# A change to a kernel

A Trainium2 kernel in raw Bass. Each change is traced through the code before it is run; then its result is given, and at the end why.

## The inputs

From the reference program:

~~~python
D_MODEL = 1024
BATCH = 1
SEQ = 512
DEPTH = 2
DEC_BATCH = 8
DEC_SEQ = 1
PAST_LEN = 512
PAGE_SIZE = 128
N_MIXERS = 2
N_HEADS = 16
HEAD_DIM = D_MODEL // N_HEADS
D_FF = 2816
CONV_WIDTH = 31
D_PLE = 256
Q_BLOCK = 128
RMS_EPS = 1e-6
LN_EPS = 1e-5
LOGIT_BIAS_INIT = -7.0
N_ATTN_LAYERS = (DEPTH + 1) // 2
N_CONV_LAYERS = DEPTH // 2
kernel_name = "stickbreaking_conformer_macaron_step"
~~~

The reference program's inputs, by name, type and shape:

~~~text
x_prompt: float32 [1, 512, 1024]
x_sample: float32 [8, 1, 1024]
cache_k: float32 [1, 40, 128, 16, 64]
cache_v: float32 [1, 40, 128, 16, 64]
state_conv: float32 [1, 8, 30, 1024]
page_table: int32 [8, 4]
p_prompt: float32 [2, 1, 512, 256]
p_sample: float32 [2, 8, 1, 256]
norm_ffn1: float32 [2, 1024]
ffn1_wg: float32 [2, 1024, 2816]
ffn1_wu: float32 [2, 1024, 2816]
ffn1_wd: float32 [2, 2816, 1024]
norm_mix: float32 [2, 1024]
attn_w_qkv: float32 [1, 1024, 3072]
attn_q_norm: float32 [1, 64]
attn_k_norm: float32 [1, 64]
attn_logit_bias: float32 [1, 16]
attn_w_o: float32 [1, 1024, 1024]
conv_w_in: float32 [1, 1024, 2048]
conv_w_dw: float32 [1, 31, 1024]
conv_b_dw: float32 [1, 1024]
conv_ln_g: float32 [1, 1024]
conv_ln_b: float32 [1, 1024]
conv_w_out: float32 [1, 1024, 1024]
norm_ffn2: float32 [2, 1024]
ffn2_wg: float32 [2, 1024, 2816]
ffn2_wu: float32 [2, 1024, 2816]
ffn2_wd: float32 [2, 2816, 1024]
norm_ple: float32 [2, 1024]
ple_w_gate: float32 [2, 1024, 1024]
ple_w_proj: float32 [2, 256, 1024]
~~~

## The kernel

This version passes the check below. Parts that the changes do not touch are left out, as marked.

~~~python
from contextlib import ExitStack
import concourse.bass as bass
from concourse import mybir
F32 = mybir.dt.float32
F32R = mybir.dt.float32r
BF16 = mybir.dt.bfloat16
I32 = mybir.dt.int32
ACT = mybir.ActivationFunctionType
ALU = mybir.AluOpType
AX = mybir.AxisListType
ds = bass.ds
P = 128
D = 1024
KD = D // P
# ... lines 15 to 42 left out
def build(nc, io):
    ctx = ExitStack()
    with ctx:
# ... lines 46 to 56 left out
        sumsq = sb("sumsq", [P, T])
# ... lines 58 to 158 left out
        y_sum_ok = sem("y_sum_ok")
# ... lines 160 to 1283 left out
        y_ok = sem("y_ok")
# ... lines 1285 to 1301 left out
            n0 = C["slab"]
            def both(k):
                for c in range(2):
                    src = io["conv_w_in"][0].rearrange("(k p) f -> p k f", p=P)[:, :, ds(c * D + k * P, P)]
                    load_slab(sp, n0 + 2 * k + c, c, src, KD)
            def shifted(k):
                sp.wait_ge(g_ok, 2 * k + 1)
                if k >= 2:
                    sp.wait_ge(taps_mm, k - 1)
                sp.dma_start(g_rows[k % 2], g_pad[:, k % 2, :]).then_inc(g_rows_in, 16)
                sp.wait_ge(g_rows_in, 16 * k + 16)
                for j in range(4):
                    sp.dma_start(g4[j * Q:(j + 1) * Q, k % 2, :, :],
                                 g_rows[k % 2].rearrange("(g c) t -> c g t", g=4)[:, :, j:j + GW]).then_inc(g4_in[k % 2], 16)
            def diag_back(k):
                sp.dma_start(diag4[:, k, :, :, :].rearrange("p g i c -> p (g i c)"), diag_rows[k]).then_inc(diag4_in[k], 16)
            both(0)
            both(1)
            sp.wait_ge(slab_used, n0)
            sp.wait_ge(diag_rows_in, 16 * KD)
            diag_back(0)
            diag_back(1)
            sp.dma_start(st_rows[:, :, :], io["state_conv"][0].rearrange("(a b) w f -> a (b w) f", a=2).rearrange(
                "a r f -> r a f")).then_inc(state_in, 16)
            both(2)
            shifted(0)
            sp.wait_ge(state_in, 16)
            for b in range(NS // 2):
                rows = st_rows[b * PAD + 1:(b + 1) * PAD, :, :]
                out = io["new_conv_sample"][0].rearrange("(a b) w f -> b w a f", a=2)
                both(b + 3)
                diag_back(b + 2)
                sp.dma_start(out[b, 0:PAD - 1, :, :], rows).then_inc(conv_out, 16)
                shifted(b + 1)
            both(KD - 1)
            for k in range(KD - 3, KD):
                if k < KD - 1:
                    diag_back(k + 1)
                shifted(k)
        def conv_tail_sp(sp):
            sp.wait_ge(tail_ok, 1)
            sp.dma_start(io["new_conv_prompt"][0, 0], cv_tok[0:PAD, :]).then_inc(conv_out, 16)
            sp.dma_start(io["new_conv_sample"][0, :, PAD - 1, :], cv_tok[PAD:, :]).then_inc(conv_out, 16)
        def conv_pe(pe):
            n0, t0 = C["slab"], C["tile"]
            def tile(k, c, wait_h=False):
                pe.wait_ge(slab_lo, n0 + 2 * k + c + 1)
                pe.wait_ge(evac, t0 + 2 * k + c - 1)
                wait_k = (lambda k: pe.wait_ge(h_lo_ok, C["xt"] - KD + k + 1)) if wait_h else None
                products(pe, slot(c), c, 0, range(KD), h_hi, h_lo, 0, True, True, wait_k).then_inc(slab_used, 1)
            def taps_pe(k):
                pe.wait_ge(g4_in[k % 2], 64 * (k // 2 + 1))
                pe.wait_ge(diag4_in[k], 16)
                if k < 2:
                    pe.wait_ge(state_ok, 3)
                else:
                    pe.wait_ge(y_ok, k - 1)
                for i in range(GROUPS):
                    for g in range(4):
                        ins = pe.matmul(ps[g * Q:(g + 1) * Q, 3, k % 2, :], diag4[:, k, g, i, :],
                                        g4[:, k % 2, g, 4 * i:4 * i + TP], start=i == 0, stop=i == GROUPS - 1)
                ins.then_inc(taps_mm, 1)
            def across(s, src, first=True, last=True):
                for b in range(2):
                    ins = pe.matmul(slot(s)[:, b, :], ones[:, :], src[:, b * HALF:(b + 1) * HALF], start=first, stop=last)
                if last:
                    ins.then_inc(ln_mm, 1)
            tile(0, 0, True)
            pe.wait_ge(evac, t0)
            stat_pe(pe, C)
            tile(0, 1)
            tile(1, 0)
            pe.wait_ge(state_in, 16)
            R = 4 * PAD
            for s in range(2):
                if s:
                    pe.wait_ge(rms_ok, C["norm"] + 1)
                for k in range(s * 4, s * 4 + 4):
                    for a in range(2):
                        ins = pe.transpose(ps[:, 2 + s, k // 2 % 2, (k % 2) * 2 * R + a * R:(k % 2) * 2 * R + (a + 1) * R],
# ... lines 1382 to 1404 stand in the diff
            across(2, y[:, KD - 1, :], False, True)
            pe.wait_ge(ysq_ok, KD)
            across(1, square[:, (KD - 1) % 2, :], False, True)
        CO = at["mixout", 1]
        def conv_out_sp(sp):
            w = io["conv_w_out"][0]
            for s in range(4):
                sp.wait_ge(slab_lo, CO["slab"] + s - 1)
                sp.dma_start(w_raw[:, s % 2, 0:D].rearrange("p (k c) -> p k c", k=2),
                             w.rearrange("(k p) f -> p k f", p=P)[:, 2 * s:2 * s + 2, 0:4 * P]).then_inc(slab_in[s % 2], 16)
            for m in range(4, KD):
                load_slab(sp, CO["slab"] + m, m % 2, slab_src(w, m), KD)
        def conv_out_pe(pe):
            n0, t0 = CO["slab"], CO["tile"]
            pe.wait_ge(tail_ok, 1)
            def add(s, kk, m):
                return products(pe, slot(m), s % 2, (kk * 4 + m) * P, range(1), c_hi, c_lo, 2 * s + kk,
                                s == 0 and kk == 0, s == 3 and kk == 1)
            for s in range(3):
                pe.wait_ge(slab_lo, n0 + s + 1)
                for kk in range(2):
                    pe.wait_ge(c_lo_ok, 2 * s + kk + 1)
                    for m in range(4):
                        ins = add(s, kk, m)
                ins.then_inc(slab_used, 1)
            pe.wait_ge(slab_lo, n0 + 4)
            pe.wait_ge(c_lo_ok, KD)
            for m in range(4):
                for kk in range(2):
                    ins = add(3, kk, m)
                ins.then_inc(early_mm if m < 3 else slab_used, 1)
            for m in range(4, KD):
                pe.wait_ge(slab_lo, n0 + m + 1)
                pe.wait_ge(evac, t0 + (m - 3 if m < 6 else m - 1))
                products(pe, slot(m % 2), m % 2, 0, range(KD), c_hi, c_lo, 0, True, True).then_inc(slab_used, 1)
        def conv_out_act(act):
            n0 = CO["slab"]
            def post(m):
                x_post_act(act, CO, 1, 2, m, m % 2)
            for m in range(2, 5):
                split_hi(act, n0 + m, (n0 + m) // 2, m % 2)
            post(0)
            post(1)
            split_hi(act, n0 + 5, (n0 + 5) // 2, 1)
            post(2)
            post(3)
            for m in range(6, KD):
                split_hi(act, n0 + m, (n0 + m) // 2, m % 2)
                post(m - 2)
        def conv_out_dve(dve):
            n0 = CO["slab"]
            def add(m):
                if m < 3:
                    dve.wait_ge(early_mm, m + 1)
                else:
                    dve.wait_ge(slab_used, n0 + m + 1)
                s = m if m < 4 else m % 2
                xm = halves(x[:, m, :])
                dve.tensor_tensor(xm, slot(s), xm, ALU.add).then_inc(evac, 1)
            for m in range(2, 5):
                split_lo(dve, n0 + m, m % 2)
            add(0)
            add(1)
            x_post_dve(dve, CO, 1, 2, 0)
            add(2)
            x_post_dve(dve, CO, 1, 2, 1)
            add(3)
            split_lo(dve, n0 + 5, 1)
            x_post_dve(dve, CO, 1, 2, 2)
            x_post_dve(dve, CO, 1, 2, 3)
            for m in range(6, KD):
# ... lines 1476 to 1482 stand in the diff
                split_hi(act, n0 + j, n0 // 2, j)
                prev(j)
            def sigmoid(k):
                act.wait_ge(evac, C["tile"] + 2 * k + 2)
                act.activation(s_act[:, :], s_gate[:, :], ACT.Sigmoid).then_inc(act_fn, 1)
            for j in range(2):
                split_hi(act, n0 + 2 + j, n0 // 2 + 1, j)
                if j == 0:
                    stat_act(act, C)
            def squared(k):
                act.wait_ge(dev_ok, k + 1)
                if k >= 2:
                    act.wait_ge(d_sum_ok, k - 1)
                act.activation(square[:, k % 2, :], dev[:, :], ACT.Square).then_inc(ysq_ok, 1)
            sigmoid(0)
            for k in range(1, KD):
                if k < KD - 1:
                    for j in range(2):
                        split_hi(act, n0 + 2 * k + 2 + j, n0 // 2 + k + 1, j)
# ... lines 1502 to 1513 stand in the diff
            act.activation(s_gate[:, :], s_gate[:, :], ACT.Ln, bias=eps[:, 1:2]).then_inc(var_ok, 1)
            act.wait_ge(var_ok, 1)
            act.activation(s_up[:, :], s_gate[:, :], ACT.Exp, scale=-0.5).then_inc(var_ok, 1)
            for k in range(KD):
                act.wait_ge(yn_ok, k + 1)
                act.activation(y[:, k, :], y[:, k, :], ACT.Silu, scale=gains[:, 9 * KD + k:9 * KD + k + 1],
                               bias=gains[:, 10 * KD + k:10 * KD + k + 1]).then_inc(c_fn, 1)
                act.wait_ge(c_fn, k + 1)
                act.activation(c_hi[:, k, :], y[:, k, :], ACT.Copy).then_inc(c_hi_ok, 1)
        def conv_dve(dve, prev_evac, prev_lo):
            n0, t0 = C["slab"], C["tile"]
            for j in range(2):
                prev_evac(j)
                split_lo(dve, n0 + j, j)
                prev_lo(j)
            dve.memset(g_pad[:, :, 0:PAD], 0.0).then_inc(state_ok, 1)
            dve.wait_ge(rms_ok, C["norm"] + 1)
            def state():
                for s in range(2):
                    dve.wait_ge(state_mm, s + 1)
                    for b in range(2):
                        ins = dve.tensor_copy(st[:, s * 4 + b * 2:s * 4 + b * 2 + 2, :, :],
                                              ps[:, 2 + s, b, 0:2 * NS * PAD].rearrange("p (k b w) -> p k b w", k=2, b=NS))
                    ins.then_inc(state_ok, 1)
            def state_sum():
                dve.wait_ge(state_ok, 3)
                dve.tensor_tensor(st[:, :, :, :], st[:, :, :, :],
                                  taps[:, 0:PAD * KD].rearrange("p (w k) -> p k w", k=KD).unsqueeze(2).broadcast_to(
                                      [P, KD, NS, PAD]), ALU.mult).then_inc(st_prod, 1)
                dve.wait_ge(st_prod, 1)
                dve.tensor_reduce(y[:, :, TP:T], st[:, :, :, :], AX.X, ALU.add).then_inc(ys_ok, 1)
                dve.wait_ge(ys_ok, 1)
                dve.tensor_tensor(y[:, :, TP:T], y[:, :, TP:T], gains[:, 8 * KD:9 * KD].unsqueeze(2).broadcast_to(
                    [P, KD, NS]), ALU.add).then_inc(ys_ok, 1)
            def tap(w, k):
                return taps[:, w * KD + k:w * KD + k + 1]
            def gated(k):
                dve.wait_ge(act_fn, C["fn"] + k + 1)
                if k >= 2:
                    dve.wait_ge(g_rows_in, 16 * (k - 1))
                dve.tensor_tensor(g_pad[:, k % 2, PAD:PAD + TP], s_up[:, 0:TP], s_act[:, 0:TP], ALU.mult).then_inc(g_ok, 1)
                dve.tensor_tensor(g_last[:, k, :], s_up[:, TP - PAD:T], s_act[:, TP - PAD:T], ALU.mult).then_inc(g_ok, 1)
            def deviation(k):
                dve.wait_ge(mean_4_ok, 1)
                dve.wait_ge(y_ok, k + 1)
                if k:
                    dve.wait_ge(ysq_ok, k)
                dve.tensor_tensor(dev[:, :], y[:, k, :], mean_4[:, :], ALU.subtract).then_inc(dev_ok, 1)
            def own_taps(k):
                o0 = (TAPS - TAPS_PE) * k
                for i, w in enumerate(range(TAPS_PE, TAPS)):
                    acc = (own_a, own_b)[i % 2][:, k % 2, :]
# ... lines 1566 to 1571 stand in the diff
                        dve.wait_ge(own_ok, o0 + i - 1)
                        ins = dve.scalar_tensor_tensor(acc, src, tap(w, k), acc, ALU.mult, ALU.add)
                    ins.then_inc(own_ok, 1)
            def finish(k):
                o1 = (TAPS - TAPS_PE) * (k + 1)
                dve.wait_ge(taps_mm, k + 1)
                dve.wait_ge(own_ok, o1 - 1)
                dve.tensor_tensor(own_b[:, k % 2, :], own_b[:, k % 2, :], ps[:, 3, k % 2, :], ALU.add).then_inc(sum_ok, 1)
                dve.wait_ge(g_ok, 2 * k + 2)
                dve.wait_ge(ys_ok, 2)
                dve.scalar_tensor_tensor(y[:, k, TP:T], g_last[:, k, PAD:], tap(PAD, k), y[:, k, TP:T], ALU.mult, ALU.add)
                dve.wait_ge(sum_ok, k + 1)
                dve.wait_ge(own_ok, o1)
                dve.tensor_tensor(y[:, k, 0:TP], own_a[:, k % 2, :], own_b[:, k % 2, :], ALU.add).then_inc(y_ok, 1)
            scaled(dve, s_up[:, :], 0, n0)
            split_lo(dve, n0 + 2, 0)
            scaled(dve, s_gate[:, :], 1, n0 + 1)
            split_lo(dve, n0 + 3, 1)
            gated(0)
            state()
            for k in range(1, KD):
                dve.wait_ge(g_ok, 2 * k)
                scaled(dve, s_up[:, :], 0, n0 + 2 * k)
                if k < KD - 1:
                    split_lo(dve, n0 + 2 * k + 2, 0)
                own_taps(k - 1)
                scaled(dve, s_gate[:, :], 1, n0 + 2 * k + 1)
                if k < KD - 1:
                    split_lo(dve, n0 + 2 * k + 3, 1)
# ... lines 1601 to 1613 stand in the diff
            deviation(KD - 1)
            dve.wait_ge(ln_mm, 2)
            dve.wait_ge(ysq_ok, KD)
            dve.scalar_tensor_tensor(halves(dev[:, :]), slot(2), 1.0 / D, halves(mean_4[:, :]),
                                     ALU.mult, ALU.subtract).then_inc(off_ok, 1)
            def centred(k):
                dve.wait_ge(dev_ok, k + 1)
                if k < KD - 1:
                    dve.wait_ge(y_sum_ok, k + 1)
                if k < 5:
                    yk = halves(y[:, k, :])
                    dve.scalar_tensor_tensor(yk, slot(2), 1.0 / D, yk, ALU.mult, ALU.subtract).then_inc(yc_ok, 1)
                else:
                    dve.wait_ge(mean_ok, 1)
                    dve.tensor_tensor(y[:, k, :], dev[:, :], y[:, k, :], ALU.subtract).then_inc(yc_ok, 1)
            for k in range(3):
                centred(k)
            dve.wait_ge(ln_mm, 3)
            dve.wait_ge(off_ok, 2)
            dve.scalar_tensor_tensor(halves(s_gate[:, :]), slot(1), 1.0 / D, halves(s_act[:, :]),
                                     ALU.mult, ALU.subtract).then_inc(off_ok, 1)
            dve.tensor_scalar(halves(dev[:, :]), slot(2), 1.0 / D, None, ALU.mult).then_inc(mean_ok, 1)
            centred(3)
            centred(4)
            dve.wait_ge(var_ok, 2)
            for k in range(KD):
                dve.wait_ge(yc_ok, k + 1)
                dve.scalar_tensor_tensor(y[:, k, :], y[:, k, :], -1.0, s_up[:, :], ALU.mult, ALU.mult).then_inc(yn_ok, 1)
                if 0 < k < 4:
                    centred(k + 4)
                if k:
                    conv_lo(dve, k - 1)
            conv_lo(dve, KD - 1)
        def conv_lo(dve, k):
            dve.wait_ge(c_hi_ok, k + 1)
            dve.tensor_tensor(c_lo[:, k, :], y[:, k, :], c_hi[:, k, :].bitcast(F32), ALU.subtract).then_inc(c_lo_ok, 1)
        def conv_pool(pool):
            pass
        def diags_pool(pool):
            n0 = at["up1", 1]["slab"]
            pool.wait_ge(slab_used, n0)
            pool.wait_ge(taps_rows_in, 16)
            for j in range(4):
                pool.dma_start(tap4[j * Q:(j + 1) * Q, :, :, :].rearrange("p g k i -> p g (k i)"),
                               taps_rows.rearrange("(g c) (j r) -> j c g r", g=4, j=4)[j]).then_inc(tap4_in, 16)
            pool.tensor_tensor(ident4[:, :], ident[:, 0:Q], ident[:, Q:2 * Q], ALU.add).then_inc(ident4_ok, 1)
            for g in (2, 3):
                pool.wait_ge(ident4_ok, g - 1)
                pool.tensor_tensor(ident4[:, :], ident4[:, :], ident[:, g * Q:(g + 1) * Q], ALU.add).then_inc(ident4_ok, 1)
            pool.wait_ge(ident4_ok, 3)
            pool.wait_ge(tap4_in, 64)
            for k in range(KD):
                pool.wait_ge(slab_used, n0 + 4 * k + 4)
                if k:
                    pool.wait_ge(diag_rows_in, 16 * k)
                pool.tensor_tensor(diag_made[:, :, :, :], ident4[:, :].unsqueeze(1).unsqueeze(1).broadcast_to([P, 4, GROUPS, Q]),
                                   tap4[:, :, k, :].unsqueeze(3).broadcast_to([P, 4, GROUPS, Q]), ALU.mult).then_inc(diag4_ok, 1)
                pool.wait_ge(diag4_ok, k + 1)
                pool.dma_start(diag_rows[k], diag_made[:, :, :, :].rearrange("p g i c -> p (g i c)")).then_inc(diag_rows_in, 16)
        def conv_sums_pool(pool):
            def add_y(k):
                pool.wait_ge(y_ok, k + 1)
                if k == 0:
                    pool.wait_ge(stat_mm, C["norm"] + 1)
                    pool.tensor_copy(y_sum[:, :], y[:, 0, :]).then_inc(y_sum_ok, 1)
                else:
                    pool.wait_ge(y_sum_ok, k)
                    if k == 4:
                        pool.wait_ge(ln_mm, 1)
                    pool.tensor_tensor(y_sum[:, :], y_sum[:, :], y[:, k, :], ALU.add).then_inc(y_sum_ok, 1)
            def add_d(k):
                pool.wait_ge(ysq_ok, k + 1)
                if k == 0:
                    pool.wait_ge(rms_ok, C["norm"] + 1)
                    pool.tensor_copy(d_sum[:, :], square[:, 0, :]).then_inc(d_sum_ok, 1)
                else:
                    pool.wait_ge(d_sum_ok, k)
# ... lines 1691 to 1701 stand in the diff
        def ple_sp(sp, a, layer):
            n0 = a["slab"]
            for g in range(2):
                src = io["ple_w_proj"][layer].rearrange("(k p) f -> p k f", p=P)[:, :, g * 4 * P:(g + 1) * 4 * P]
                sp.wait_ge(slab_lo, n0 + g - 1)
                sp.dma_start(w_raw[:, g, 0:KP * 4 * P].rearrange("p (k c) -> p k c", k=KP), src).then_inc(slab_in[g], 16)
            with sp.Fori(0, KD // 2) as half:
                for j in range(2):
                    load_slab(sp, n0 + 2 + 2 * half + j, j, slab_src(io["ple_w_gate"][layer], 2 * half + j), KD)
            if layer == 0:
                load_p(sp, 1)
            else:
                for m in range(KD):
                    sp.wait_ge(y_tok, 2 * m + 2)
                    sp.dma_start(io["y_prompt"][0].rearrange("(n p) f -> p n f", p=P)[:, :, m * P:(m + 1) * P],
                                 out_tok[:, m % 2, :, :]).then_inc(y_out[m % 2], 16)
                sp.dma_start(io["y_sample"].rearrange("b a f -> (b a) f"), outs_tok[:, :]).then_inc(y_out[0], 16)
        def ple_pe(pe, a, layer):
            n0, t0 = a["slab"], a["tile"]
            pe.wait_ge(p_in, 32 * (layer + 1))
            for k in range(KP):
                for n in range(NT):
                    pe.transpose(ps[:, 2 + k, 0, n * P:(n + 1) * P], p_tok[:, n, k * P:(k + 1) * P], ident[:, :])
                pe.transpose(ps[:, 2 + k, 1, 0:NS], ps_tok[:, k * P:(k + 1) * P], ident[0:NS, 0:NS]).then_inc(p_t, 1)
            for m in range(KD):
                g, q = divmod(m, 4)
                if q == 0:
                    pe.wait_ge(slab_lo, n0 + g + 1)
                if m == 0:
                    pe.wait_ge(p_lo_ok, 2 * KP * (layer + 1))
                pe.wait_ge(evac, t0 + m - 1)
                for k in range(KP):
                    w = slice((k * 4 + q) * P, (k * 4 + q + 1) * P)
                    for n, (wt, mv) in enumerate(((w_hi, p_hi), (w_hi, p_lo), (w_lo, p_hi))):
                        for b in range(2):
                            ins = pe.matmul(ps[:, m % 2, b, 0:HALF], wt[:, g, w], mv[:, k, b * HALF:(b + 1) * HALF],
                                            start=k == 0 and n == 0, stop=k == KP - 1 and n == 2)
                ins.then_inc(slab_used if q == 3 else pp_mm, 1)
            def gate(m, s, wait_h=False):
                pe.wait_ge(slab_lo, n0 + 3 + m)
                pe.wait_ge(evac, t0 + KD + m - 1)
                wait_k = (lambda k: pe.wait_ge(h_lo_ok, at["down2", layer]["xt"] + k + 1)) if wait_h else None
                products(pe, slot(s), s, 0, range(KD), h_hi, h_lo, 0, True, True, wait_k).then_inc(slab_used, 1)
            def turned(m):
                pe.wait_ge(x_new, KD + m + 1)
                pe.wait_ge(y_tok, 2 * m - 2) if m > 1 else None
                for n in range(NT):
                    pe.transpose(ps[:, 2 + m % 2, 0, n * P:(n + 1) * P], x[:, m, n * P:(n + 1) * P], ident[:, :])
                pe.transpose(ps[0:NS, 2 + m % 2, 1, 0:P], x[:, m, TP:T], ident[:, :]).then_inc(y_mm, 1)
            gate(0, 0, True)
            stat_pe(pe, dict(a, xt=at["down2", layer]["xt"] + KD))
            gate(1, 1)
            if layer == 0:
                with pe.Fori(1, KD // 2) as half:
                    gate(2 * half, 0)
                    gate(2 * half + 1, 1)
            else:
                pe.wait_ge(rms_ok, a["norm"] + 1)
                for m in range(2, KD):
                    gate(m, m % 2)
                    if m >= 4:
                        turned(m - 4)
                for m in range(4, KD):
                    turned(m)
        def ple_act(act, a, layer, prev):
            n0 = a["slab"]
            split_hi(act, n0, n0 // 2, 0)
            for k in range(KP):
                act.wait_ge(p_t, KP * layer + k + 1)
                act.activation(p_hi[:, k, 0:TP], ps[:, 2 + k, 0, :], ACT.Copy).then_inc(p_hi_ok, 1)
                act.activation(p_hi[:, k, TP:T], ps[:, 2 + k, 1, 0:NS], ACT.Copy).then_inc(p_hi_ok, 1)
            prev(0)
            split_hi(act, n0 + 1, n0 // 2, 1)
            prev(1)
            split_hi(act, n0 + 2, n0 // 2 + 1, 0)
            split_hi(act, n0 + 3, n0 // 2 + 1, 1)
            stat_act(act, a)
            def sigmoid(m):
                act.wait_ge(evac, a["tile"] + KD + m + 1)
                act.activation(s_act[:, :], s_gate[:, :], ACT.Sigmoid).then_inc(act_fn, 1)
            def finish(m):
                if layer == 0:
                    act.wait_ge(x_new, m + 1)
                    act.wait_ge(acc_ok, a["xt"] + m - 1)
                    act.activation(square[:, m % 2, :], x[:, m, :],
                                   ACT.Square).then_inc(sq_ok, 1)
                else:
                    act.wait_ge(y_mm, m + 1)
                    if m >= 2:
                        act.wait_ge(y_out[m % 2], 16 * (m // 2))
                    act.activation(out_tok[:, m % 2, :, :].rearrange("p n f -> p (n f)"), ps[:, 2 + m % 2, 0, :],
                                   ACT.Copy).then_inc(y_tok, 1)
                    act.activation(outs_tok[:, m * P:(m + 1) * P], ps[0:NS, 2 + m % 2, 1, 0:P], ACT.Copy).then_inc(y_tok, 1)
            def next_h(m):
                act.activation(h_hi[:, m, :], x[:, m, :], ACT.Copy, scale=gain_col(1, 0, m)).then_inc(h_hi_ok, 1)
            for m in range(KD):
# ... lines 1798 to 1804 left out
                if layer == 0:
                    finish(m)
                elif m >= 4:
                    finish(m - 4)
# ... lines 1809 to 1812 left out
            if layer == 1:
                for m in range(4, KD):
                    finish(m)
# ... lines 1816 to 1896 left out
        after = {}
# ... lines 1898 to 1974 left out
~~~

## The check

Each version is built for the chip and then run in the instruction-level simulator with its race detector on. The run must end, and the outputs must be finite and agree with the reference within bounds. A version can fail by a data race, a semaphore race, a deadlock, NaN or inf, wrong values, a read of memory that it has not written, or a refusal by the build. The simulator fills memory that was never written with NaN and refuses most reads of bytes that still belong to an earlier tile. The race detector takes semaphore waits and drains, with what follows from them, as order. Queue order serves between TensorE's matmuls and transposes, except in the row-tile case below; on another engine it does not order a compute instruction's write after an earlier compute instruction's read, whatever the distance. It also counts as data races, when nothing orders them, two engines on one PSUM bank and 32-partition quadrant, reads included; two matmuls from different row tiles of one tiling mode into one bank and quadrant; and two Pool instructions in which different Q7 cores both read or both write the same 16 partitions, the cores being counted from each operand's start partition. A wait on an engine's compute instruction covers its earlier compute instructions. Most reads of SBUF or PSUM bytes last written under another tensor's name are refused, padding included.

## Change 1, to the kernel above

~~~diff
--- before.py
+++ after.py
@@ -1382,23 +1382,23 @@
                                            st_rows[:, a, k * P:(k + 1) * P], ident[0:R, 0:R])
                 ins.then_inc(state_mm, 1)
             tile(1, 1)
-            taps_pe(0)
             for k in range(2, KD):
                 tile(k, 0)
-                tile(k, 1)
-                if k == 5:
+                if k == 6:
                     pe.wait_ge(y_sum_ok, 4)
                     across(2, y_sum)
-                taps_pe(k - 1)
+                taps_pe(k - 2)
+                tile(k, 1)
+            taps_pe(KD - 2)
             pe.wait_ge(g_ok, 2 * KD)
             pe.wait_ge(evac, t0 + 2 * KD)
             for k in range(KD):
                 ins = pe.transpose(ps[0:PAD + NS, 0, k // 4, k % 4 * P:(k % 4 + 1) * P], g_last[:, k, :], ident[:, :])
             ins.then_inc(tail_mm, 1)
+            taps_pe(KD - 1)
             pe.wait_ge(mean_4_ok, 1)
             pe.wait_ge(y_sum_ok, KD - 1)
             across(2, y_sum, True, False)
-            taps_pe(KD - 1)
             pe.wait_ge(d_sum_ok, KD - 1)
             across(1, d_sum, True, False)
             pe.wait_ge(y_ok, KD)
@@ -1476,7 +1476,7 @@
                 split_lo(dve, n0 + m, m % 2)
                 add(m - 2)
                 x_post_dve(dve, CO, 1, 2, m - 2)
-        DEVS = {k: {5: (0, 1), 6: (2, 3, 4), 7: (5, 6)}.get(k, ()) for k in range(KD)}
+        DEVS = {k: {6: (0, 1, 2), 7: (3, 4, 5)}.get(k, ()) for k in range(KD)}
         def conv_act(act, prev):
             n0 = C["slab"]
             for j in range(2):
@@ -1502,12 +1502,13 @@
                 sigmoid(k)
                 for d in DEVS[k]:
                     squared(d)
+            squared(KD - 2)
             for j in range(2):
                 split_hi(act, CO["slab"] + j, CO["slab"] // 2, j)
-            squared(KD - 1)
             act.wait_ge(tail_mm, 1)
             act.activation(cv_tok[:, :], ps[0:PAD + NS, 0, :, :].rearrange("p b t -> p (b t)"), ACT.Copy).then_inc(tail_ok, 1)
             act.preload_act_table_set(LOG_EXP)
+            squared(KD - 1)
             act.wait_ge(off_ok, 1)
             act.activation(s_act[:, :], dev[:, :], ACT.Square).then_inc(off_ok, 1)
             act.wait_ge(off_ok, 3)
@@ -1566,6 +1567,8 @@
                     src = g_pad[:, k % 2, w:w + TP]
                     if i < 2:
                         dve.wait_ge(g_ok, 2 * k + 1)
+                        if k >= 2:
+                            dve.wait_ge(y_ok, k - 1)
                         ins = dve.tensor_scalar(acc, src, tap(w, k), gains[:, 8 * KD + k:8 * KD + k + 1] if i == 0 else None,
                                                 ALU.mult, *((ALU.add,) if i == 0 else ()))
                     else:
@@ -1601,13 +1604,16 @@
                 gated(k)
                 if k == 1:
                     state_sum()
-                finish(k - 1)
-                if k == 5:
+                else:
+                    finish(k - 2)
+                if k == 6:
                     dve.wait_ge(ln_mm, 1)
                     dve.tensor_scalar(halves(mean_4[:, :]), slot(2), 2.0 / D, None, ALU.mult).then_inc(mean_4_ok, 1)
                 for d in DEVS[k]:
                     deviation(d)
             own_taps(KD - 1)
+            finish(KD - 2)
+            deviation(KD - 2)
             for j in range(2):
                 split_lo(dve, CO["slab"] + j, j)
             finish(KD - 1)
@@ -1691,11 +1697,12 @@
                     pool.tensor_tensor(d_sum[:, :], d_sum[:, :], square[:, k % 2, :], ALU.add).then_inc(d_sum_ok, 1)
             for k in range(5):
                 add_y(k)
-            for k in range(5, KD):
+            for k in range(6, KD):
                 for d in DEVS[k]:
                     add_d(d)
-                if k < KD - 1:
-                    add_y(k)
+                add_y(k - 1)
+            add_y(KD - 2)
+            add_d(KD - 2)
         y_mm = sem("y_mm")
         y_tok = sem("y_tok")
         y_out = [sem("y_out0"), sem("y_out1")]
~~~

### Trace

1. Hunks in order.
 - PE conv loop: `taps_pe(k - 2)` now sits between `tile(k, 0)` and `tile(k, 1)`, `across(2, y_sum)` moves to k = 6, and `taps_pe(6)` and `taps_pe(7)` follow the loop. It touches PSUM slots 0, 1, 2 and 3, `taps_mm` and `ln_mm`.
 - `DEVS`: deviations 0,1,2 at k = 6 and 3,4,5 at k = 7.
 - ACT: `squared(6)` comes before the next stage's `split_hi`, and `squared(7)` after the table preload. It touches `square`, `dev` and `ysq_ok`.
 - `own_taps`: a new `y_ok` wait for k >= 2, on `own_a`/`own_b`.
 - DVE loop: `finish(k - 2)` replaces `finish(k - 1)`, `mean_4` moves to k = 6, and `finish(6)` and `deviation(6)` come after the loop.
 - Pool: the order and count of `add_y`/`add_d`, on `y_sum`, `d_sum`, `y_sum_ok` and `d_sum_ok`.

2. PE taps: is PSUM slot 3 free? `taps_pe(k)` for k >= 2 waits `y_ok >= k - 1`, so `finish(k-2)` is done. That finish read `ps[:, 3, k % 2, :]` earlier on DVE, and the wait covers it. For k = 0 and 1, `pe.wait_ge(state_ok, 3)` covers the state copies out of slot 3. Middle trip k = 4: `taps_pe(2)` needs `y_ok` 1, which `finish(0)` gave in DVE trip 2. Last: `taps_pe(7)` needs `y_ok` 6, from `finish(5)` in DVE trip 7. The banks are ordered.

3. Does the delayed tap deadlock with SP? `tile(k, 1)` now waits behind `taps_pe(k-2)`, which needs `shifted(k-2)`. SP's `shifted(b+1)` follows `both(b+3)`, which needs the splits for pair b+2, made in DVE trip b+1. The second of those follows `tile(b+1, 1)`, hence `taps_pe(b-1)`, hence `shifted(b-1)`, which SP issued two trips earlier. `shifted(k)` itself waits `taps_mm >= k - 1`, i.e. `taps_pe(k-2)`; for k = 4 that is `taps_pe(2)`, in PE trip 4, whose needs include `shifted(2)` and `y_ok` 1. No cycle appears in the printed lines; the internals of `load_slab` are left out.

4. `across(2, y_sum)` at k = 6 needs `y_sum_ok` 4, so y 0 to 3, so `finish(3)`, in DVE trip 5. `add_y(4)` on Pool waits `ln_mm` 1 before it changes `y_sum`. DVE waits `ln_mm` 1 before reading slot 2, and the next write of slot 2 waits `mean_4_ok` 1. This place is guarded on both sides.

5. Can `own_taps(k)` overwrite `own_a[:, k % 2]` while `finish(k-2)` reads it? The added `dve.wait_ge(y_ok, k - 1)` requires that finish. For k = 2 it is `finish(0)` in trip 2, while `own_taps(2)` runs in trip 3. For k = 7 it is `finish(5)` in trip 7, before `own_taps(7)` after the loop. The wait is reachable and sufficient.

6. `gated(k)` overwrites `g_pad[:, k % 2]`, read by `own_taps(k-2)`. The old `finish(k-2)` with its `own_ok` wait used to precede it and no longer does. However, `gated(k)` waits `act_fn` from `sigmoid(k)`, which waits `evac` from the gate `scaled` of trip k, queued after `own_taps(k-1)` and so after `own_taps(k-2)`. A wait on that instruction covers the earlier DVE reads. The SP read is covered by `g_rows_in >= 16 * (k - 1)`.

7. ACT and deviations: trip 6 gives `deviation(0)`, `(1)`, `(2)`. `deviation(2)` waits `ysq_ok` 2, and `squared(2)` waits `d_sum_ok` 1, from `add_d(0)`. Pool reaches `add_d(0)` after `add_y(4)`, which needs `y_ok` 5 and `ln_mm` 1. `finish(4)` precedes the deviations in trip 6, so both arrive. `squared(6)` waits `dev_ok` 7 from the post-loop `deviation(6)`, ahead of `split_lo`. `squared(7)` waits `dev_ok` 8, whose `finish(7)` needs `taps_pe(7)`, after the tail transposes, which do not need `squared(7)`. No hang is found here.

8. Pool count by hand. `for k in range(5): add_y(k)` gives y 0 to 4 and `y_sum_ok` 5. Then `for k in range(6, KD)`: k = 6 does `add_d` 0,1,2 and `add_y(5)`, count 6; k = 7 does `add_d` 3,4,5 and `add_y(k - 1)` = `add_y(6)`, count 7. After the loop `add_y(KD - 2)` is `add_y(6)` again, count 8. Question: was the loop meant to stop one short, or is the last call a duplicate? The bounds are plain: y[6] is added twice. The removed code had 5 and 6 once each.

9. What orders the second `add_y(6)`? It waits `y_ok` 7 and `y_sum_ok >= 6`. The first `add_y(6)` only takes the count from 6 to 7, so the second does not wait for it, although it reads and writes the `y_sum` that the first writes. Completion of the preceding Pool instruction is thus not waited for; the Trainium skill's page "GPSIMD Engine Reference" says completion gates what waits on the semaphore and does not hold back the next Pool instruction.

10. On PE, `pe.wait_ge(y_sum_ok, KD - 1)` passes at 7, after the first `add_y(6)`, and `across(2, y_sum, True, False)` then reads `y_sum`. The second `add_y(6)` writes the same 128 partitions and waits on nothing from PE after that read. PE does not wait for 8. The write and the read are unordered.

11. A third pair: DVE `centred(6)` waits `y_sum_ok >= 7` and then writes `y[:, 6, :]`, while the duplicate reads `y[:, 6, :]`. Its only protection was that count, which the first add already meets. Depending on timing, the mean would also count y[6] twice, a wrong-value fault besides.

12. `d_sum`: `add_d` 0,1,2,3,4,5,6 gives seven counts, matching `d_sum_ok >= KD - 1`. This chain is consistent. All `y_sum_ok` increments come from Pool alone, so no wait is met by increments of different engines.

13. Weighing: no hang was found and no operand rule is broken. The duplicated `add_y(KD - 2)` leaves accesses to `y_sum` unordered on every schedule: Pool against Pool first, then Pool's write against PE's read, and Pool's read of y[6] against DVE's write. Wrong sums would come later, at the comparison. The forecast is a data race on `y_sum`.

Verdict before the run: it fails with a data race (chance of passing: 3 in 100).

### Result

The version failed with a data race.

~~~text
RaceCondition: Single-core race (core 0)
READ(sumsq) without proper synchronization with prior op WRITE(sumsq) which is Pool instruction #113, but this READ is only synchronized with Pool instructions through #111.
Prior Instruction I-1822 :  PL TensorTensor wait:S[y_sum_ok]>=6 out=[dt.float32@sumsq_set:[[520, 128], [1, 520]]] in=[dt.float32@sumsq_set:[[520, 128], [1, 520]], dt.float32@y_set+3120:[[4160, 128], [1, 520]]] op=AluOpType.add  update:S[y_sum_ok]++1
Current Instruction I-1825 :  PL TensorTensor wait:S[y_sum_ok]>=6 out=[dt.float32@sumsq_set:[[520, 128], [1, 520]]] in=[dt.float32@sumsq_set:[[520, 128], [1, 520]], dt.float32@y_set+3120:[[4160, 128], [1, 520]]] op=AluOpType.add  update:S[y_sum_ok]++1
~~~

## Trying a fix

Steps 8 and 9 found it. I-1822 and I-1825 are the two `add_y(6)` adds, both reading `y_set+3120` (6 × 520) and both waiting `y_sum_ok` 6; `sumsq_set` holds `y_sum`. The call after the loop is surplus, so it is removed.

~~~diff
--- before.py
+++ after.py
@@ -1702,5 +1702,4 @@
                     add_d(d)
                 add_y(k - 1)
-            add_y(KD - 2)
             add_d(KD - 2)
         y_mm = sem("y_mm")
~~~

`y_sum_ok` now ends at 7, which is what PE and `centred(6)` wait for, and each y from 0 to 6 is added once, so steps 10 and 11 close too. `add_d(6)` still brings `d_sum_ok` to 7. The delayed finishes stay ordered, because `own_taps(k)` waits `y_ok` k - 1 and `deviation(6)` waits 7. The remaining risk is a second fault in the moved taps or in helpers left out. Chance of passing: 86 in 100.

The patched version passed the check.

The run confirms that dropping the extra call clears the reported pair and that no further fault shows in the simulator; the patched version was not run on a chip. The patch cures the fault: y[0] to y[6] each enter `y_sum` once, and the last add's wait for 6 needs `add_y(5)`. It adds no wait and gives up no part of the change. The printed `add_d` calls hold no such repeat.

## Why change 1 failed

The deciding rule comes from the message: queue order on Pool does not order a read after an earlier write. A wait that needs the increment of the earlier add, or of a Pool compute instruction after it, would order the pair, and so would a drain between them; the wait for 6 needs neither increment.

Before the change each `add_y(k)` with k >= 1 waited for count k, and each index occurred once, so only the add just before it could bring the count that far. PE's wait for 7 likewise named the last add.

Harm on a chip depends on the timing: y[6] enters `y_sum` twice, and PE's `across` read, which waits only for 7, may come before, during or after the second write (not run).

The trace in hindsight. Steps 8 and 9 decided it: the hand count finds `add_y(6)` twice, and the wait for 6 does not cover the add that moves the count to 7. The message settles that the Pool pair is reported first. It gives `sumsq` as the storage of `y_sum`; the trace does not name it and did not need it.

Step 10, the PE pair, is not named by the message and stays not run; the patched version does not have it, since its seventh add is its last. Step 3 rested on the left-out body of `load_slab`; the passing run bears out its absence of a cycle in the simulator.

Step 11 is false where it calls the count the only protection, and step 13 repeats its DVE pair. DVE waits `ln_mm` 3 before `centred(6)`, PE raises that count after its wait for `d_sum_ok` 7, and the seventh `d_sum_ok` comes from `add_d(6)`, which follows the duplicate on Pool. A wait on that instruction covers the duplicate's read of y[6], so DVE's write comes after it. The forecast's "steps 10 and 11 close too" therefore has only step 10's race to close, besides the double count of y[6] that step 11 also names.

To carry over. When a change regroups unrolled accumulation calls, list the index of every call, including those after the loop; a repeated index adds a term twice, and where the wait's count is computed from the index, the wait can pass before the predecessor is done.
